# A change to a kernel

A Trainium2 kernel in Tile. Each change is traced through the code before it is run; then its result is given, and at the end why.

## The inputs

From the reference program:

~~~python
D_MODEL = 1024
BATCH = 1
SEQ = 512
DEPTH = 2
CHUNK = 64
QBLOCK = 128
N_A = DEPTH // 2
N_B = DEPTH - N_A
FOX_HEADS = 16
FOX_HEAD_DIM = 64
FOX_WIDTH = FOX_HEADS * FOX_HEAD_DIM
MLA_HEADS = 16
MLA_NOPE = 128
MLA_ROPE = 64
MLA_V = 128
KV_LORA = 256
Q_LORA = 768
ROPE_THETA = 10000.0
D_FF = 2816
CONV_W = 3
EPS = 1e-6
N_EVEN = (DEPTH + 1) // 2
N_ODD = DEPTH // 2
NSA_HEADS = 8
HEAD_DIM = 64
KV_GROUPS = 2
HEADS_PER_GROUP = NSA_HEADS // KV_GROUPS
N_BRANCH = 3
CMP_BLOCK = 32
CMP_STRIDE = 16
CMP_HIDDEN = 128
SEL_BLOCK = 64
SEL_TOPK = 8
WINDOW = 512
Q_BLOCK = 128
FORCE_BONUS = 1e4
NEG = -1e30
POOL_WIDTH = D_MODEL // 2
POOL_WINDOWS = (2, 4, 8, 16)
POOL_GROUPS = len(POOL_WINDOWS)
POOL_GROUP_DIM = POOL_WIDTH // POOL_GROUPS
NSA_WIDTH = NSA_HEADS * HEAD_DIM
KV_WIDTH = KV_GROUPS * HEAD_DIM
GATE_WIDTH = NSA_HEADS * N_BRANCH
IN_WIDTH = NSA_WIDTH + N_BRANCH * 2 * KV_WIDTH + GATE_WIDTH + POOL_WIDTH
MIX_WIDTH = NSA_WIDTH + POOL_WIDTH
CONV_WIDTH = 31
def setup_inputs(seed=0):
    out = dict(first_inputs(seed))
    for name, value in second_inputs(seed + 1).items():
        if name != "x":
            out[name + "_2"] = value
    return out
def setup_inputs(seed=0):
    import zlib
    import numpy as np
    out = dict(_drawn_inputs(seed))
    spreads = {}
    factors = {'fox_norm': 8.0,
     'kv_in_norm': 8.0,
     'kv_norm': 8.0,
     'mla_norm': 8.0,
     'q_norm': 8.0,
     'ffn_norm': 4.072,
     'ffn_conv_b': 8.0,
     'cmp_pos_k_2': 22.455,
     'conv_b_pw1_2': 5.916,
     'conv_b_dw_2': 3.107,
     'conv_ln_b_2': 6.224,
     'conv_b_pw2_2': 3.853}
    for name, (base, spread) in spreads.items():
        noise = np.random.default_rng([zlib.crc32(name.encode()), seed]).standard_normal(out[name].shape)
        drawn = base * np.exp(spread * noise) if base else spread * noise
        out[name] = __import__('jax').numpy.asarray(drawn.astype(out[name].dtype))
    for name, factor in factors.items():
        out[name] = (out[name] * factor).astype(out[name].dtype)
    return out
~~~

## The kernel

This version passes the check below. Parts that the changes do not touch are left out, as marked.

~~~python
from contextlib import ExitStack
import numpy as np
import concourse.bass as bass
import concourse.tile as tile
from concourse import mybir
from concourse._compat import with_exitstack
F32 = mybir.dt.float32
F32R = mybir.dt.float32r
AF = mybir.ActivationFunctionType
OP = mybir.AluOpType
AX = mybir.AxisListType
PSUM = bass.MemoryType.PSUM
P = 128
T = 512
D = 1024
NC8 = D // P
NQ = T // P
FF = 2816
HF = FF // P
RAW = 1024
NEGM = -1e30
EPS = 1e-6
_INS = [
# ... lines 24 to 30 left out
_VECS = {}
def _blocks(w, col_sets):
    k = w.shape[0] // P
    r = w.reshape(k, P, w.shape[1])
    return np.ascontiguousarray(
        np.stack([r[:, :, c].transpose(1, 0, 2).reshape(P, -1) for c in col_sets])
    )
def _cols(*starts, n=P):
    return np.concatenate([np.arange(s, s + n) for s in starts])
def _pad_rows(a, rows=P):
    out = np.zeros((rows, a.shape[1]), a.dtype)
    out[: a.shape[0]] = a
    return out
def _lay_out(i):
    g = {n: np.asarray(i[n]) for n in _INS}
    o = {}
    o["xt"] = np.ascontiguousarray(g["x"][0].T.reshape(NC8, P, T).transpose(1, 0, 2).reshape(P, -1))
    vec = []
    at = 0
    def add(name, a):
        nonlocal at
        _VECS[name] = (at, a.shape[1])
        at += a.shape[1]
        vec.append(_pad_rows(a))
    def fm(v):
        return v.reshape(-1, P).T
    add("fox_norm", fm(g["fox_norm"][0]))
    add("kv_in", fm(g["kv_in_norm"]))
# ... lines 59 to 83 left out
    def per_tile(w):
        return _blocks(w, [_cols(m * P) for m in range(w.shape[1] // P)])
    def pairs(w, half):
        return _blocks(w, [_cols(j * P + s) for j in range(half // P) for s in (0, half)])
    w = g["w_fox_in"][0]
    o["fox_qk"] = pairs(w[:, : 2 * D], D)
# ... lines 90 to 133 left out
    o["mix_p"] = np.concatenate([_blocks(mo[512 + h * 256 : 768 + h * 256], [_cols(b * T, n=T) for b in range(2)]) for h in range(2)])
    o["pw1"] = pairs(g["conv_w_pw1_2"][0], D)
    o["pw2"] = per_tile(g["conv_w_pw2_2"][0])
    q = np.arange(P)[:, None]
    c = np.arange(T)[None, :] - 384
    f = np.float32
    o["c_ident"] = np.eye(P, dtype=f)
    o["c_causal"] = np.where(c <= q, 0.0, NEGM).astype(f)
    o["c_chunk"] = np.where(c < (q // 64 + 1) * 64, 0.0, NEGM).astype(f)
    o["c_alibi"] = np.stack(
        [np.where(c <= q, f(2.0 ** -(h + 1)) * (c - q).astype(f), NEGM).astype(f) for h in range(8)]
    )
    inv = f(10000.0) ** (-np.arange(0, 64, 2, dtype=f) / f(64))
    ang = (np.arange(T, dtype=f)[:, None] * inv[None, :]).astype(f)
    cs, sn = np.cos(ang).T, np.sin(ang).T
    o["c_rope"] = np.ascontiguousarray(
        np.concatenate([np.tile(cs, (4, 1)), np.concatenate([-sn, sn, -sn, sn])], axis=1).astype(f)
    )
    n = np.arange(32)[None, None, :]
    t = (np.arange(NQ)[None, :, None] * P + np.arange(P)[:, None, None])
    dist = t - (n * 16 + 31)
    ok = (dist >= 0) & (n < 31)
    o["c_cmp"] = np.concatenate(
        [np.where(ok, -dist.astype(f), 256.0 * NEGM).reshape(P, -1), (t[:, :, 0] >= 31).astype(f)], axis=1
    ).astype(f)
    o["c_inv"] = np.tile(
        np.concatenate([1.0 / np.minimum(np.arange(16) + 1.0, wd) for wd in (2, 4, 8, 16)])[None], (P, 1)
    ).astype(f)
    return o
PRIO_DMA = 300
PRIO_W = 100
FOX_NS = 2100.0
MLA_NS = 4000.0
NSA_NS = 900.0
def NORM(V, G):
    return G
CONV_V = 0.65
CONV_ON = [(0, "g"), (1, "v"), (2, "g"), (3, "v"), (4, "g"), (5, "v"), (6, "p"), (7, "p")]
EDGE = 1.0
class _Fill:
    def __init__(self, due=0.0):
        self.q = []
        self.due = 0.0
        self.left = due
    def push(self, name, gen, at=None):
        self.q.insert(len(self.q) if at is None else at, (name, gen))
    def run(self, ns):
        self.due += ns
        while self.q and self.due > 0:
            try:
                step = next(self.q[0][1])
                self.due -= step
                self.left -= step
            except StopIteration:
                self.q.pop(0)
        if not self.q:
            self.due = 0.0
    def share(self, part):
        self.run(max(self.left, 0.0) * part)
    def _all(self, gen):
        for step in gen:
            self.left -= step
    def need(self, name):
        while any(n == name for n, _ in self.q):
            self._all(self.q.pop(0)[1])
    def drain(self):
        while self.q:
            self._all(self.q.pop(0)[1])
@with_exitstack
def _body(ctx, tc, a, out, stop=None):
    nc = tc.nc
    V, S, G, PE = nc.vector, nc.scalar, nc.gpsimd, nc.tensor
    cp = ctx.enter_context(tc.tile_pool(name="cp", bufs=1))
    wp = ctx.enter_context(tc.tile_pool(name="wp", bufs=3))
    xp = ctx.enter_context(tc.tile_pool(name="xp", bufs=1))
    tp = ctx.enter_context(tc.tile_pool(name="tp", bufs=1))
    ps = ctx.enter_context(tc.tile_pool(name="ps", bufs=8, space=PSUM))
    def phase(name):
        return tc.tile_pool(name=name, bufs=1, reuse_waits="tile")
    def bank(name="acc"):
        return ps.tile([P, T], F32, tag="ps", name=name)
    nvec = a["vecs"].shape[1]
    vecs = cp.tile([P, nvec], F32, name="vecs")
    x = xp.tile([P, NC8, T], F32, name="x")
    xs = [xp.tile([P, NC8, T], F32R, name="xs" + s) for s in "hl"]
    ident = cp.tile([P, P], F32, name="ident")
    nc.sync.dma_start(vecs[:, :NC8], a["vecs"][:, :NC8])
    def load_x():
        for c in range(NC8):
            nc.sync.dma_start(x[:, c], a["xt"][:, c * T : (c + 1) * T])
            if c == 1:
                yield
        nc.sync.dma_start(ident, a["c_ident"])
        nc.sync.dma_start(vecs[:, NC8:], a["vecs"][:, NC8:])
        yield
    ones = cp.tile([P, P], F32, name="ones")
    G.memset(ones, 1.0)
    mhalf = cp.tile([P, NQ], F32, name="mhalf")
    G.memset(mhalf, -0.5)
    def vec(name, j, rows=P):
        o = _VECS[name][0] + j
        return vecs[:rows, o : o + 1]
    def bc(t):
        return t.bitcast(F32)
    def split(hi, lo, src, scale=None):
        if scale is None:
            S.copy(hi, src)
            V.tensor_sub(lo, src, bc(hi))
        else:
            S.activation(hi, src, AF.Copy, scale=scale)
            V.scalar_tensor_tensor(lo, src, scale, bc(hi), op0=OP.mult, op1=OP.subtract)
    def load(src, k):
        n = src.shape[-1]
        with tc.high_priority(offset=PRIO_DMA):
            raw = wp.tile([P, RAW], F32, tag="raw", name="raw", bufs=3)
            nc.sync.dma_start(raw[:, :n], src)
        with tc.high_priority(offset=PRIO_W):
            hi = wp.tile([P, RAW], F32R, tag="hi", name="hi")
            lo = wp.tile([P, RAW], F32R, tag="lo", name="lo")
            split(hi[:, :n], lo[:, :n], raw[:, :n])
        return [z[:, :n].rearrange("p (k c) -> p k c", k=k) for z in (hi, lo)]
    def mm3(acc, lh, ll, rh, rl, first, last):
        PE.matmul(acc, lh, rh, start=first, stop=False)
        PE.matmul(acc, lh, rl, start=False, stop=False)
        PE.matmul(acc, ll, rh, start=False, stop=last)
    STEP = 3 * 216.0
    def lin(acc, w, act, ks, cols, first=True, last=True, w0=0):
        wh, wl = w
        ah, al = act
        for n, k in enumerate(ks):
            mm3(acc, wh[:, k - w0, cols], wl[:, k - w0, cols], ah[:, k], al[:, k],
                first and n == 0, last and n == len(ks) - 1)
            yield STEP
    def go(gen):
        for _ in gen:
            pass
    def sl(m, n=P):
        return slice(m * n, (m + 1) * n)
    class Stats:
        def __init__(self):
            self.s = None
        def add(self, src, on=None, scale=1.0):
            sq = tp.tile([P, T], F32, name="sq", tag="sq", bufs=3)
            if on is None:
                S.activation(sq, src, AF.Square, scale=scale)
            else:
                on.tensor_mul(sq, src, src)
            if self.s is None:
                self.s = tp.tile([P, T], F32, name="ssum", tag="sq", bufs=3)
                G.tensor_copy(self.s, sq)
            else:
                G.tensor_add(self.s, self.s, sq)
        def sums(self):
            pt = bank("pst")
            for i in range(NQ):
                PE.matmul(pt[:, i : i + 1], self.s[:, sl(i)], ones[:, 0:1], start=True, stop=True)
            return pt[:, :NQ]
    def rsqrt(dst, src, n, eps):
        v = tp.tile([P, NQ], F32, name="var", tag="var", bufs=2)
        V.tensor_scalar(v, src, 1.0 / n, eps, op0=OP.mult, op1=OP.add)
        G.tensor_tensor(dst, v, mhalf, op=OP.pow)
    def spread(r, pool, name):
        dg = tp.tile([P, T], F32, name="dg", tag="sq", bufs=3)
        for i in range(NQ):
            V.tensor_scalar(dg[:, sl(i)], ident, r[:, i : i + 1], None, op0=OP.mult)
        pr = bank("pr")
        PE.matmul(pr, ones, dg, start=True, stop=True)
        rb = pool.tile([P, T], F32, name=name, tag=name)
        S.copy(rb, pr)
        return rb
    class Norm:
        def __init__(self, st, n, pool, name, tiles=2):
            self.st, self.n, self.pool, self.name = st, n, pool, name
            self.left = tiles
            self.put_off = []
            self.t = self.b = None
        def step(self):
            if self.t is None:
                self.t = self.pool.tile([P, NQ], F32, name=self.name + "t", tag=self.name + "t", bufs=2)
                self.square(self.t)
            elif self.b is None:
                self.b = spread(self.t, self.pool, self.name)
                for f in self.put_off:
                    f()
                self.put_off = []
        def square(self, t):
            rsqrt(t, self.st.sums(), self.n, EPS)
        def tick(self):
            self.left -= 1
            if self.left <= 0:
                self.step()
        def after(self, f):
            if self.b is None:
                self.put_off.append(f)
            else:
                f()
        def force(self):
            self.step()
            self.step()
    def hl(pool, n, name, bufs=1):
        return [pool.tile([P, n, T], F32R, name=name + s, tag=name + s, bufs=bufs) for s in "hl"]
    rp = ctx.enter_context(tc.tile_pool(name="rp", bufs=1))
    def split_x(gname, dst=None, st=None, square_on=None):
        dst = dst or xs
        for c in range(NC8):
            split(dst[0][:, c], dst[1][:, c], x[:, c], vec(gname, c))
            if st is not None:
                st.add(x[:, c], square_on)
    def norm_in(gname, square_on=None):
        st = Stats()
        split_x(gname, None, st, square_on)
        return Norm(st, D, rp, "r")
    def add_x(c, acc):
        V.tensor_add(x[:, c], x[:, c], acc)
    def out_proj(name, act, nk, per, blocks, b0=0, k0=0, late=False):
        ah, al = [z[:, k0 : k0 + nk] for z in act]
        for b in range(0, blocks, 2):
            tiles = []
            for bb in (b, b + 1):
                w = load(a[name][b0 + bb], nk)
                for m in range(per):
                    tiles.append((bank(), w, sl(m), bb * per + m))
                    if not late:
                        acc = tiles[-1][0]
                        yield from lin(acc, w, (ah, al), range(nk), sl(m))
                        add_x(bb * per + m, acc)
            if late:
                for ks in (range(nk - 1), range(nk - 1, nk)):
                    for acc, w, cols, m in tiles:
                        yield from lin(acc, w, (ah, al), ks, cols, ks[0] == 0, ks[-1] == nk - 1)
                        if ks[-1] == nk - 1:
                            add_x(m, acc)
    own = [slice(0, 64), slice(64, P)]
    def stack_q(f, s, name, pool):
        t = pool.tile([P, T], F32R, name=name, tag=name)
        S.copy(t[own[s]], f[own[s]])
        V.tensor_sub(t[own[1 - s]], f[own[s]], bc(t[own[s]]))
        return t
    def stack_k(f, s, ka, kl):
        S.copy(ka[own[s]], f[own[s]])
        V.tensor_copy(ka[own[1 - s]], f[own[s]])
        V.tensor_sub(kl[own[s]], f[own[s]], bc(ka[own[s]]))
    class Head:
        def __init__(self, pool, score, mask, scale, value, done, rows_scale=None, po=None):
            self.__dict__.update(locals())
        def scores(self):
            pool = self.pool
            nm = pool.tile([P, NQ], F32, name="nm", tag="nm", bufs=3)
            sm = pool.tile([P, NQ], F32, name="sm", tag="sm", bufs=3)
            self.p = []
            for i in range(NQ):
                n = P * (i + 1)
                acc = bank("sc")
                self.score(acc[:, :n], i, n)
                lg = pool.tile([P, n], F32, name=f"lg{i}", tag=f"lg{i}", bufs=2)
                V.tensor_tensor_reduce(out=lg, in0=acc[:, :n], in1=self.mask[:, T - n :], scale=-self.scale,
                                       scalar=3e38, op0=OP.add, op1=OP.min, accum_out=nm[:, i : i + 1])
                S.activation(lg, lg, AF.Exp, bias=nm[:, i : i + 1], scale=-1.0, accum_out=sm[:, i : i + 1])
                self.p.append(lg)
            rc = pool.tile([P, NQ], F32, name="rc", tag="rc", bufs=3)
            V.reciprocal(rc, sm)
            if self.rows_scale is not None:
                V.tensor_mul(rc, rc, self.rows_scale)
            for i in range(NQ):
                NORM(V, G).tensor_scalar(self.p[i], self.p[i], rc[:, i : i + 1], None, op0=OP.mult)
        def transposes(self):
            self.pt = []
            for j in range(NQ):
                n = T - P * j
                pt = bank("pt")
                for i in range(j, NQ):
                    PE.transpose(pt[:, sl(i - j)], self.p[i][:, sl(j)], ident)
                ph = self.pool.tile([P, n], F32R, name=f"ph{j}", tag=f"ph{j}")
                pl = self.pool.tile([P, n], F32R, name=f"pl{j}", tag=f"pl{j}")
                split(ph, pl, pt[:, :n])
                self.pt.append((ph, pl))
        def values(self):
            po = self.po or [bank("po"), True]
            for j in range(NQ):
                vh, vl = self.value(j)
                mm3(po[0][:, P * j :], vh, vl, *self.pt[j], po[1] and j == 0, self.done is not None and j == NQ - 1)
            po[1] = False
            if self.done is not None:
                self.done(po[0])
    def pipeline(prep, n, fill):
        hs = [prep(0)]
        weight = [EDGE if t < 2 or t >= n else 1.0 for t in range(n + 2) for _ in range(3)]
        weight[-1] = 0.0
        for t in range(n + 2):
            for part in range(3):
                here = weight.pop(0)
                fill.share(here / max(here + sum(weight), 1.0))
                if part == 0 and t < n:
                    hs[t].scores()
                if part == 1:
                    if t + 1 < n:
                        hs.append(prep(t + 1))
                    if t >= 2:
                        hs[t - 2].values()
                if part == 2 and 1 <= t <= n:
                    hs[t - 1].transposes()
    def fox():
        with ExitStack() as es:
            pool = es.enter_context(phase("f_x"))
            cm = pool.tile([P, T], F32, name="cm")
            nc.sync.dma_start(cm, a["c_causal"])
            qb = [pool.tile([P, T], F32R, name=f"qb{s}") for s in range(2)]
            kb = [pool.tile([P, T], F32R, name=f"kb{s}") for s in range(2)]
            for s in range(2):
                G.memset(bc(qb[s]), 0.0)
                G.memset(bc(kb[s]), 0.0)
                G.memset(bc(qb[s][64 - 64 * s : 66 - 64 * s]), 1.0)
            vs, fs = {}, {}
            o = hl(pool, 8, "o")
            cum = pool.tile([16, 2, T], F32R, name="cum")
            wf = load(a["fox_f"][0], NC8)
            next(x_loads)
            w0 = load(a["fox_qk"][0], NC8)
            next(x_loads)
            w1 = load(a["fox_qk"][1], NC8)
            norm = norm_in("fox_norm", V)
            accs = [bank("pf"), bank("pq"), bank("pk")]
            for k in range(NC8):
                for acc, w, m in zip(accs, (wf, w0, w1), (16, P, P)):
                    mm3(acc[:m], w[0][:, k, :m], w[1][:, k, :m], xs[0][:, k], xs[1][:, k], k == 0, k == NC8 - 1)
            norm.step()
            def forget():
                z = pool.tile([16, T], F32, name="z", tag="qf", bufs=4)
                z2 = pool.tile([16, T], F32, name="z2", tag="qf", bufs=4)
                V.tensor_mul(z, accs[0][:16], norm.b[:16])
                V.tensor_scalar(z, z, vec("b_f", 0, 16), -1.0, op0=OP.add, op1=OP.mult)
                S.activation(z2, z, AF.Abs)
                S.activation(z2, z2, AF.Exp, scale=-1.0)
                S.activation(z2, z2, AF.Ln, bias=1.0)
                V.scalar_tensor_tensor(z, z, 0.0, z2, op0=OP.max, op1=OP.add)
                V.tensor_tensor_scan(out=z2, data0=z, data1=z, initial=0.0, op0=OP.add, op1=OP.bypass)
                V.tensor_copy(cum[:, 0], z2)
                V.tensor_sub(cum[:, 1], z2, bc(cum[:, 0]))
            def qk_out(p, m, acc):
                f = pool.tile([P, T], F32, name="qf", tag="qf", bufs=4)
                if m == 0:
                    fs[p] = [f]
                    V.scalar_tensor_tensor(f, acc, 0.125, norm.b, op0=OP.mult, op1=OP.mult)
                else:
                    fs[p].append(f)
                    V.tensor_mul(f, acc, norm.b)
            norm.after(forget)
            norm.after(lambda: qk_out(0, 0, accs[1]))
            norm.after(lambda: qk_out(0, 1, accs[2]))
            def v_task(c):
                v = vs[c] = [pool.tile([P, NQ, 256], F32R, name="v" + s, tag="v" + s, bufs=2) for s in "hl"]
                acv = [bank("pv") for _ in range(NQ)]
                for kh in range(2):
                    wh, wl = load(a["fox_v"][c * 2 + kh], 4)
                    for i in range(NQ):
                        for k in range(4):
                            kk = kh * 4 + k
                            mm3(acv[i][:, :256], xs[0][:, kk, sl(i)], xs[1][:, kk, sl(i)], wh[:, k],
                                wl[:, k], kk == 0, kk == 7)
                            yield STEP / 2
                    norm.tick()
                for i in range(NQ):
                    split(v[0][:, i], v[1][:, i], acv[i][:, :256], norm.t[:, i : i + 1])
            def qk_task(p):
                for m in range(2):
                    w = load(a["fox_qk"][2 * p + m], NC8)
                    acc = bank("pq")
                    yield from lin(acc, w, xs, range(NC8), sl(0))
                    qk_out(p, m, acc)
            fill = _Fill(7 * 16 * STEP + 3 * 16 * STEP + 32 * STEP)
            go(v_task(0))
            norm.force()
            for p in range(1, 8):
                fill.push(("qk", p), qk_task(p))
                if p % 2 == 0:
                    fill.push(("v", p // 2), v_task(p // 2))
                if p == 6:
                    fill.push("out0", out_proj("fox_out", o, 4, 2, 4))
            def prep(h):
                p, s = divmod(h, 2)
                fill.need(("qk", p))
                f = fs[p]
                rw = own[s]
                qa = stack_q(f[0], s, f"qa{s}", pool)
                V.tensor_copy(qb[s][rw], f[0][rw])
                ka = pool.tile([P, T], F32R, name=f"ka{s}", tag=f"ka{s}")
                stack_k(f[1], s, ka, kb[s])
                e0 = 64 - 64 * s
                nc.sync.dma_start(bc(kb[s][e0 : e0 + 2]), bc(cum[h : h + 1]))
                def score(acc, i, n):
                    PE.matmul(acc, qa[:, sl(i)], ka[:, :n], start=True, stop=False)
                    PE.matmul(acc, qb[s][:, sl(i)], kb[s][:, :n], start=False, stop=True)
                def value(j):
                    fill.need(("v", p // 2))
                    return [z[:, j, sl(p % 2)] for z in vs[p // 2]]
                def done(po):
                    split(o[0][rw, p], o[1][rw, p], po[rw])
                return Head(pool, score, cm, 1.0, value, done)
            pipeline(prep, 16, fill)
            fill.drain()
            go(out_proj("fox_out", o, 4, 2, 4, 4, 4, True))
    def ffn(wi, wo, gname, convw, l):
        with phase(wi) as pool:
            norm = norm_in(gname)
            hs = hl(pool, HF, "h")
            ys = {}
            def evict(t, acc):
                j, m = divmod(t, 2)
                y = ys[m] = pool.tile([P, T], F32, name=f"y{m}", tag=f"y{m}", bufs=2)
                if convw:
                    u = pool.tile([P, T], F32, name="u", tag="u", bufs=2)
                    V.tensor_mul(u, acc, norm.b)
                    jj = j + HF * m
                    S.activation(y, u, AF.Identity, scale=vec(f"cw{l}2", jj), bias=vec(f"cb{l}", jj))
                    for sh in (1, 2):
                        V.scalar_tensor_tensor(y[:, sh:], u[:, : T - sh], vec(f"cw{l}{2 - sh}", jj), y[:, sh:],
                                               op0=OP.mult, op1=OP.add)
                else:
                    V.tensor_mul(y, acc, norm.b)
                if m == 1:
                    g, v = ys[0], ys[1]
                    S.activation(g, g, AF.Silu)
                    V.tensor_mul(g, g, v)
                    split(hs[0][:, j], hs[1][:, j], g)
# ... lines 558 to 569 left out
    def conv_ffn(l):
        ffn(f"ffn_in{l}", f"ffn_out{l}", f"ffn_norm{l}", True, l)
    def swiglu(l):
        ffn(f"swi_in{l}", f"swi_out{l}", f"ffn2_{l}", False, l)
    def mla():
        with ExitStack() as es:
# ... lines 576 to 578 left out
            kra = kp.tile([P, T], F32R, name="kra")
            krl = [kp.tile([P, T], F32R, name=f"krl{s}") for s in range(2)]
            for s in range(2):
                G.memset(bc(krl[s]), 0.0)
            cm = kp.tile([P, T], F32, name="cm")
            nc.sync.dma_start(cm, a["c_chunk"])
            cr = kp.tile([P, T], F32, name="cr")
            sr = kp.tile([P, T], F32, name="sr")
            def tables(rb):
                for n, t in enumerate((cr, sr)):
                    nc.sync.dma_start(t, a["c_rope"][:, sl(n, T)])
                    V.tensor_mul(t, t, rb)
            def rotate(acc, pool, rows=P):
                sw = pool.tile([P, T], F32, name="sw", tag="qf", bufs=2)
                for b in range(0, rows, 64):
                    S.copy(sw[b : b + 32], acc[b + 32 : b + 64])
                    S.copy(sw[b + 32 : b + 64], acc[b : b + 32])
                t1 = pool.tile([P, T], F32, name="t1", tag="t1", bufs=2)
                V.tensor_mul(t1[:rows], acc[:rows], cr[:rows])
                V.tensor_mul(sw[:rows], sw[:rows], sr[:rows])
                V.tensor_add(t1[:rows], t1[:rows], sw[:rows])
                return t1
            with phase("m_x") as pool:
                xk = hl(pool, NC8, "xk")
# ... lines 603 to 607 left out
                def low(acc, m, st, dst, gname):
                    f = pool.tile([P, T], F32, name="ckv", tag="qf", bufs=2)
                    V.tensor_mul(f, acc, norm.b)
                    st.add(f)
                    split(dst[0][:, m], dst[1][:, m], f, vec(gname, m))
                def rope_k(acc):
                    tables(norm.b)
                    f = rotate(acc, pool, 64)
                    stack_k(f, 0, kra, krl[0])
                    V.tensor_copy(krl[1][64:], bc(krl[0][:64]))
# ... lines 618 to 637 left out
            pool = es.enter_context(phase("m_a"))
            o = xs
            vs, qk, fr = {}, {}, {}
            def v_task(c):
                wh, wl = load(a["uv"][c], 2)
                v = vs[c] = [pool.tile([P, NQ, 256], F32R, name="v" + s, tag="v" + s, bufs=2) for s in "hl"]
                for i in range(NQ):
                    acc = bank("pv")
                    for k in range(2):
                        mm3(acc[:, :256], lat[0][:, k, sl(i)], lat[1][:, k, sl(i)], wh[:, k], wl[:, k],
                            k == 0, k == 1)
                        yield STEP / 2
                    split(v[0][:, i], v[1][:, i], acc[:, :256], nl.t[:, i : i + 1])
            def r_task(p):
                w = load(a["uqr"][p], 6)
                acc = bank("pq")
                yield from lin(acc, w, qlat, range(6), sl(0))
                def out():
                    fr[p] = rotate(acc, pool)
                nq.after(out)
                nq.tick()
            def h_task(h):
                w = load(a["uqk"][h], 8)
                res = qk[h] = {}
                def out(nm, acc, r):
                    f = pool.tile([P, T], F32, name="qf", tag="qf", bufs=2)
                    V.tensor_mul(f, acc, r.b)
                    for z in "hl":
                        res[nm + z] = pool.tile([P, T], F32R, name=nm + z, tag=nm + z, bufs=2)
                    split(res[nm + "h"], res[nm + "l"], f)
                for nm, act, n, r, c in (("q", qlat, 6, nq, 0), ("k", lat, 2, nl, 6)):
                    acc = bank("pq")
                    yield from lin(acc, [z[:, c : c + n] for z in w], act, range(n), sl(0))
                    nq.after(lambda nm=nm, acc=acc, r=r: out(nm, acc, r))
                    nq.tick()
            fill = _Fill(16 * 8 * STEP + 8 * (6 + 4) * STEP + 3 * 32 * STEP)
            for h in range(16):
                if h % 2 == 0:
                    fill.push(("r", h // 2), r_task(h // 2))
                fill.push(("h", h), h_task(h))
                if h % 2 == 0:
                    fill.push(("v", h // 2), v_task(h // 2))
            later = {}
            def prep(h):
                p, s = divmod(h, 2)
                fill.need(("r", p))
                nq.force()
                qr = stack_q(fr[p], s, f"qr{s}", pool)
                def score(acc, i, n):
                    fill.need(("h", h))
                    qh, ql, kh, kl = [qk[h][z] for z in ("qh", "ql", "kh", "kl")]
                    mm3(acc, qh[:, sl(i)], ql[:, sl(i)], kh[:, :n], kl[:, :n], True, False)
                    PE.matmul(acc, qr[:, sl(i)], kra[:, :n], start=False, stop=False)
                    PE.matmul(acc, qr[:, sl(i)], krl[s][:, :n], start=False, stop=True)
                def value(j):
                    fill.need(("v", p))
                    return [z[:, j, sl(s)] for z in vs[p]]
                def done(po):
                    c = h % 8
                    if h >= 8:
                        fill.need(("o", h // 4 - 2))
                    split(o[0][:, c], o[1][:, c], po)
                    if h % 4 == 3:
                        n = h // 4
                        late = out_proj("mla_out", o, 4, 2, 4, 4 * n, 4 * (n % 2), n == 3)
                        if n == 3:
                            fill.drain()
                            go(late)
                        else:
                            fill.push(("o", n), late, 1)
                return Head(pool, score, cm, 192.0 ** -0.5, value, done)
            pipeline(prep, 16, fill)
            fill.drain()
    def nsa():
        with ExitStack() as es:
            kp = es.enter_context(phase("n_k"))
            o = hl(kp, 4, "o")
            qs = {}
            ka = {(b, g): kp.tile([P, T], F32R, name=f"ka{b}{g}") for b in range(2) for g in range(2)}
            kl = {(b, g): kp.tile([P, T], F32R, name=f"kl{b}{g}") for b in range(2) for g in range(2)}
# ... lines 718 to 720 left out
            vs = [kp.tile([P, NQ, 256], F32R, name="v" + s) for s in "hl"]
            gates = kp.tile([P, NQ, 24], F32, name="gates")
            ccmp = kp.tile([P, NQ * 32 + NQ], F32, name="ccmp")
            nc.sync.dma_start(ccmp, a["c_cmp"])
            cinv = kp.tile([P, 64], F32, name="cinv")
            nc.sync.dma_start(cinv, a["c_inv"])
            kcs = [kp.tile([P, 64], F32R, name="kc" + s) for s in "hl"]
            G.memset(bc(kcs[1]), 0.0)
            vcs = [kp.tile([P, 4, P], F32R, name="vc" + s) for s in "hl"]
            for s in range(2):
                G.memset(bc(vcs[s]), 0.0)
            pcs = [kp.tile([P, 2, T], F32R, name="pc" + s) for s in "hl"]
            gg = kp.tile([P, NC8], F32, name="gg")
# ... lines 734 to 741 left out
            r1 = kp.tile([P, NQ], F32, name="r1")
            def square(t):
                rsqrt(r1, st1.sums(), D, EPS)
                m2 = tp.tile([P, NQ], F32, name="m2", tag="m2")
                V.tensor_mul(m2, st2.sums(), r1)
                V.tensor_mul(m2, m2, r1)
                rsqrt(t, m2, D, EPS)
                V.tensor_mul(t, t, r1)
            norm.square = square
            def residual():
                rb1 = spread(r1, kp, "r1b")
                for c in range(NC8):
                    V.scalar_tensor_tensor(x[:, c], x[:, c], vec("final", c), rb1, op0=OP.mult, op1=OP.mult)
            with phase("n_x") as pool:
                w2 = pool.tile([P, P], F32, name="w2")
                nc.sync.dma_start(w2, a["cw2"][0])
                w2h = pool.tile([P, 2, P], F32R, name="w2h")
                w2l = pool.tile([P, 2, P], F32R, name="w2l")
                for d in range(2):
                    split(w2h[:, :, own[d]], w2l[:, :, own[d]], w2.rearrange("p (s d) -> p s d", s=2))
                def c_proj(m):
# ... lines 763 to 765 left out
                    def out():
                        bl = pool.tile([P, 16, 2, 32], F32, name="bl")
                        for g in range(2):
                            kst = pool.tile([P, T + 16], F32, name="kst", tag="kst")
# ... lines 770 to 772 left out
                            V.tensor_mul(kst[64:, : T - 1], acc[rw, 1:], norm.b[rw, 1:])
                            o_ = _VECS["pos_k" if m == 0 else "pos_v"][0]
                            for n0 in range(2):
                                cc = sl(n0, 8)
# ... lines 777 to 779 left out
                        bh[m] = pool.tile([P, 16, 64], F32R, name="bh", tag="bh", bufs=2)
                        bo[m] = pool.tile([P, 16, 64], F32R, name="bo", tag="bo", bufs=2)
# ... lines 782 to 785 left out
                def c_mlp(m):
# ... lines 787 to 793 left out
                    hd = pool.tile([P, 64], F32, name="hd")
                    S.activation(hd, ph[:, :64], AF.Gelu_apprx_tanh)
                    if m == 0:
                        hh = pool.tile([P, 64], F32R, name="hh")
                        ho = pool.tile([P, 64], F32R, name="ho")
# ... lines 799 to 804 left out
                    else:
                        hh = pool.tile([P, 2, 4, 32], F32R, name="hh4")
                        ho = pool.tile([P, 2, 4, 32], F32R, name="ho4")
# ... lines 808 to 817 left out
                def q_proj(m):
                    w = load(a["nsa_q"][m], NC8)
                    acc = bank("pq")
                    yield from lin(acc, w, xs, range(NC8), sl(0))
                    f = pool.tile([P, T], F32, name="qf", tag="qf", bufs=2)
                    V.scalar_tensor_tensor(f, acc, 0.125, norm.b, op0=OP.mult, op1=OP.mult)
                    for g in range(2):
                        qs[g, m] = stack_q(f, g, f"q{g}{m}", kp)
                def vg_proj():
                    accs = [bank("pv") for _ in range(NQ)]
                    for kb_, nk in ((0, 3), (1, 3), (2, 2)):
                        wh, wl = load(a["nsa_vg"][kb_] if kb_ < 2 else a["nsa_vh"][0], nk)
                        for i in range(NQ):
                            for k in range(nk):
# ... lines 832 to 839 left out
                def k_proj(m):
                    w = load(a["nsa_k"][m], NC8)
                    acc = bank("pk")
                    yield from lin(acc, w, xs, range(NC8), sl(0))
                    f = pool.tile([P, T], F32, name="qf", tag="qf", bufs=2)
                    V.tensor_mul(f, acc, norm.b)
                    for g in range(2):
                        stack_k(f, g, ka[m, g], kl[m, g])
                for gen in (c_proj(0), c_proj(1), vg_proj(), q_proj(0), q_proj(1), c_mlp(0), q_proj(2), c_mlp(1), q_proj(3),
                            k_proj(0), k_proj(1)):
                    go(gen)
                residual()
            pool = es.enter_context(phase("n_a"))
            po2 = hl(pool, 2, "po")
            def u_task(gi):
# ... lines 855 to 857 left out
                u = tp.tile([P, T], F32, name="u", tag="sq", bufs=3)
                V.tensor_mul(u, acc, norm.b)
                cur = u
                for st in range(gi + 1):
                    sh = 1 << st
                    nx = tp.tile([P, T], F32, name="nx", tag="sq", bufs=3)
# ... lines 864 to 867 left out
                hd = pool.tile([P, 16], F32, name="hd")
# ... lines 869 to 871 left out
                dh = pool.tile([P, T], F32R, name="dh", tag="dh")
                dl = pool.tile([P, T], F32R, name="dl", tag="dl")
# ... lines 874 to 876 left out
            def y_task(gi):
                pw = load(a["pool_w"][gi], 1)
                acc = bank("py")
                mm3(acc, pw[0][:, 0], pw[1][:, 0], *uu[gi], True, True)
                split(po2[0][:, gi % 2], po2[1][:, gi % 2], acc, vec("pool_scale", gi))
                yield STEP
            clg, csm = {}, {}
            def cmp_scores(g):
# ... lines 885 to 890 left out
                lg = clg[g] = pool.tile([P, NQ * 4, 32], F32, name=f"lg{g + 2}", tag=f"lg{3}", bufs=2)
# ... lines 892 to 896 left out
                mx = pool.tile([P, NQ * 4], F32, name="cmx", tag="cmx")
# ... lines 898 to 900 left out
                sm = pool.tile([P, NQ, 4], F32, name="csm", tag="csm")
# ... lines 902 to 906 left out
            def cmp_t(g):
                pt = bank("pt")
                for i in range(NQ):
                    PE.transpose(pt[:, sl(i)], clg[g][:, 4 * i : 4 * i + 4].rearrange("p r n -> p (r n)"), ident)
                split(pcs[0][:, g], pcs[1][:, g], pt)
            fill = _Fill(4 * 8 * STEP + 4 * STEP + 32 * STEP)
            for name in ("u0", "u1", "y0", "u2", "y1", "u3", "p0", "y2", "y3", "p1"):
                n = int(name[1])
                fill.push(name, u_task(n) if name[0] == "u" else y_task(n) if name[0] == "y" else
                          out_proj("mix_p", po2, 2, 4, 2, 2 * n, 0, n == 1))
            heads = [(r, g, b) for r in range(4) for g in range(2) for b in range(2)]
            state = {}
            def prep(t):
                r, g, b = heads[t]
                h = g * 4 + r
                if b == 0:
                    bias = state["bias", h] = pool.tile([P, T], F32, name="abias", tag="abias", bufs=2)
                    nc.sync.dma_start(bias, a["c_alibi"][h])
                def score(acc, i, n):
                    PE.matmul(acc, qs[g, r][:, sl(i)], ka[b, g][:, :n], start=True, stop=False)
                    PE.matmul(acc, qs[g, r][:, sl(i)], kl[b, g][:, :n], start=False, stop=True)
                def value(j):
                    if b == 0 and j == 0:
                        mm3(state[h][0], vcs[0][:, r], vcs[1][:, r], pcs[0][:, g], pcs[1][:, g], True, False)
                    return [z[:, j, sl(b)] for z in vs]
                def done(po):
                    split(o[0][own[g], r], o[1][own[g], r], po[own[g]])
                hd = Head(pool, score, state["bias", h], 1.0, value, done if b else None, gates[:, :, h * 3 + 1 + b])
                base = hd.values
                def values():
                    if b == 0:
                        state[h] = [bank("po"), False]
                    hd.po = state[h]
                    base()
                hd.values = values
                return hd
            cmp_scores(0)
            fill.run(4000.0)
            cmp_scores(1)
            fill.run(4000.0)
            cmp_t(0)
            cmp_t(1)
            pipeline(prep, 16, fill)
            fill.drain()
            go(out_proj("mix_o", o, 4, 2, 4, late=True))
    def conformer():
        with ExitStack() as es:
            zp = es.enter_context(phase("c_z"))
            zc = zp.tile([P, NC8, T], F32, name="zc")
            cmean = zp.tile([P, T], F32, name="cmean")
            s1 = zp.tile([P, T], F32, name="s1")
            d1 = zp.tile([P, T], F32, name="d1")
# ... lines 959 to 961 left out
            with phase("c_x") as pool:
                def conv_vector(j, z):
                    y = zc[:, j]
                    S.activation(y, z, AF.Identity, scale=vec("w_dw", j * 31 + 30), bias=vec("b_dw", j))
                    for k in range(30):
                        sh = 30 - k
                        V.scalar_tensor_tensor(y[:, sh:], z[:, : T - sh], vec("w_dw", j * 31 + k), y[:, sh:],
                                               op0=OP.mult, op1=OP.add)
                        yield 660.0
                def conv_pool(j, z):
# ... lines 972 to 974 left out
                    for k in range(33):
                        if k < 30:
                            sh = 30 - k
                            pr = pool.tile([P, T], F32, name="pr", tag="pr", bufs=4)
# ... lines 979 to 984 left out
                def conv_pe(j, z):
                    zh = pool.tile([P, T + 30], F32R, name="zh", tag="zh", bufs=2)
                    zl = pool.tile([P, T + 30], F32R, name="zl", tag="zl", bufs=2)
                    for t in (zh, zl):
                        G.memset(bc(t[:, :30]), 0.0)
                    split(zh[:, 30:], zl[:, 30:], z)
                    acc = bank("pcv")
                    dg = []
                    for k in range(31 + DG):
                        if k < 31:
                            dh = pool.tile([P, P], F32R, name="dh", tag="dh", bufs=DG + 2)
                            dl = pool.tile([P, P], F32R, name="dl", tag="dl", bufs=DG + 2)
                            split(dh, dl, ident, vec("w_dw", j * 31 + k))
                            dg.append((dh, dl))
                        if k >= DG:
                            kk = k - DG
                            mm3(acc, *dg[kk], zh[:, kk : kk + T], zl[:, kk : kk + T], kk == 0, kk == 30)
                            yield STEP
                    S.activation(zc[:, j], acc, AF.Identity, bias=vec("b_dw", j))
                DG = 6
                bg = {"v": _Fill(), "g": _Fill(), "p": _Fill()}
                def beside(gen):
                    for ns in gen:
                        bg["v"].run(ns * CONV_V)
                        bg["g"].run(ns)
                def evict(j, acc, acg):
                    sg = pool.tile([P, T], F32, name="sg", tag="sg", bufs=2)
                    V.tensor_mul(sg, acg, norm.b)
                    S.activation(sg, sg, AF.Sigmoid, bias=vec("b_pw1", 8 + j))
                    z = pool.tile([P, T], F32, name="z", tag="z", bufs=5)
                    V.tensor_mul(z, acc, norm.b)
                    V.scalar_tensor_tensor(z, z, vec("b_pw1", j), sg, op0=OP.add, op1=OP.mult)
                    on = dict(CONV_ON)[j]
                    bg[on].push(j, {"v": conv_vector, "g": conv_pool, "p": conv_pe}[on](j, z))
                for j, _ in CONV_ON:
                    accs = []
                    for m in range(2):
                        w = load(a["pw1"][2 * j + m], NC8)
                        accs.append(bank())
                        beside(lin(accs[m], w, xs, range(NC8), sl(0)))
                        norm.tick()
                    norm.after(lambda j=j, accs=accs: evict(j, *accs))
                for _, gen in bg["p"].q:
                    beside(gen)
                bg["v"].drain()
                bg["g"].drain()
            pool = es.enter_context(phase("c_y"))
            order = [j for j, _ in CONV_ON]
            for n, j in enumerate(order[:-1]):
                if n == 0:
                    continue
                V.tensor_add(s1, zc[:, order[0]] if n == 1 else s1, zc[:, j])
            pm = bank("pm")
            PE.matmul(pm, ones, s1, start=True, stop=True)
            S.activation(cmean, pm, AF.Copy, scale=1.0 / (D - P))
            st = Stats()
            for n, j in enumerate(order):
                V.tensor_sub(zc[:, j], zc[:, j], cmean)
                st.add(zc[:, j])
                if n:
                    V.tensor_add(d1, zc[:, order[0]] if n == 1 else d1, zc[:, j])
            rt = pool.tile([P, NQ], F32, name="lnt")
            dt = pool.tile([P, NQ], F32, name="lnd")
            d2 = pool.tile([P, NQ], F32, name="lnd2")
            pd = bank("pd")
            for i in range(NQ):
                PE.matmul(pd[:, i : i + 1], d1[:, sl(i)], ones[:, 0:1], start=True, stop=True)
            V.tensor_scalar(dt, pd[:, :NQ], 1.0 / D, None, op0=OP.mult)
            V.tensor_mul(d2, dt, dt)
            sq = st.sums()
            V.scalar_tensor_tensor(d2, sq, 1.0 / D, d2, op0=OP.mult, op1=OP.subtract)
            rsqrt(rt, d2, 1.0, 1e-5)
            V.tensor_mul(dt, dt, rt)
            rb = spread(rt, pool, "lnr")
            db = spread(dt, pool, "lndr")
            for c in range(NC8):
                V.tensor_mul(zc[:, c], zc[:, c], rb)
                V.tensor_sub(zc[:, c], zc[:, c], db)
                S.activation(zc[:, c], zc[:, c], AF.Silu, scale=vec("ln_g", c), bias=vec("ln_b", c))
                split(xs[0][:, c], xs[1][:, c], zc[:, c])
            for ms in ((0, 1, 2), (3, 4, 5), (6, 7)):
# ... lines 1066 to 1072 left out
    def final(gname):
        st = Stats()
        for c in range(NC8):
            st.add(x[:, c])
        norm = Norm(st, D, rp, "r")
        norm.force()
        for c in range(NC8):
            V.scalar_tensor_tensor(x[:, c], x[:, c], vec(gname, c), norm.b, op0=OP.mult, op1=OP.mult)
    stages = [fox, lambda: conv_ffn(0), mla, lambda: conv_ffn(1), lambda: None, nsa, lambda: swiglu(0),
              conformer, lambda: swiglu(1), lambda: final("final2")]
    lo, hi_ = stop or (0, len(stages))
    x_loads = load_x()
    if lo:
        for _ in x_loads:
# ... lines 1087 to 1091 left out
def kernel(**inputs):
# ... lines 1093 to 1096 left out
    aps = {
        n[3:]: nc.dram_tensor(n, v.shape, mybir.dt.from_np(v.dtype), kind="ExternalInput").ap()
        for n, v in arrays.items()
    }
    out = nc.dram_tensor("out_t", (P, NC8 * T), F32, kind="ExternalOutput").ap()
# ... lines 1102 to 1104 left out
    y = np.asarray(r.results[0]["out_t"])
    return np.ascontiguousarray(y.reshape(P, NC8, T).transpose(2, 1, 0).reshape(1, T, D))
~~~

## The check

Each version is built for the chip and then run in the instruction-level simulator with its race detector on. The run must end, and the outputs must be finite and agree with the reference within bounds. A version can fail by a data race, a semaphore race, a deadlock, NaN or inf, wrong values, a read of memory that it has not written, or a refusal by the build. The simulator fills memory that was never written with NaN and refuses most reads of bytes that still belong to an earlier tile. Tile gives a tile its slot at its first write; tiles of one tag take their slots in the order in which the code first writes them, while other ready work may be reordered; a deadlock over slots is found when the kernel is built.

## Change 1, to the kernel above

~~~diff
--- before.py
+++ after.py
@@ -169,32 +169,37 @@
     return G
 CONV_V = 0.65
 CONV_ON = [(0, "g"), (1, "v"), (2, "g"), (3, "v"), (4, "g"), (5, "v"), (6, "p"), (7, "p")]
-EDGE = 1.0
+EDGE = 2.0
 class _Fill:
     def __init__(self, due=0.0):
         self.q = []
         self.due = 0.0
         self.left = due
-    def push(self, name, gen, at=None):
-        self.q.insert(len(self.q) if at is None else at, (name, gen))
+        self.done = {"prep": 0, "scores": 0, "values": 0}
+    def push(self, name, gen, at=None, gate=None):
+        self.q.insert(len(self.q) if at is None else at, (name, gen, gate))
     def run(self, ns):
         self.due += ns
         while self.q and self.due > 0:
+            _, gen, gate = self.q[0]
+            if gate and self.done[gate[0]] < gate[1]:
+                break
             try:
-                step = next(self.q[0][1])
+                step = next(gen)
                 self.due -= step
                 self.left -= step
             except StopIteration:
                 self.q.pop(0)
-        if not self.q:
-            self.due = 0.0
+        else:
+            return
+        self.due = 0.0
     def share(self, part):
         self.run(max(self.left, 0.0) * part)
     def _all(self, gen):
         for step in gen:
             self.left -= step
     def need(self, name):
-        while any(n == name for n, _ in self.q):
+        while any(t[0] == name for t in self.q):
             self._all(self.q.pop(0)[1])
     def drain(self):
         while self.q:
@@ -417,6 +422,7 @@
                 self.done(po[0])
     def pipeline(prep, n, fill):
         hs = [prep(0)]
+        fill.done["prep"] = 1
         weight = [EDGE if t < 2 or t >= n else 1.0 for t in range(n + 2) for _ in range(3)]
         weight[-1] = 0.0
         for t in range(n + 2):
@@ -425,11 +431,14 @@
                 fill.share(here / max(here + sum(weight), 1.0))
                 if part == 0 and t < n:
                     hs[t].scores()
+                    fill.done["scores"] = t + 1
                 if part == 1:
                     if t + 1 < n:
                         hs.append(prep(t + 1))
+                        fill.done["prep"] = t + 2
                     if t >= 2:
                         hs[t - 2].values()
+                        fill.done["values"] = t - 1
                 if part == 2 and 1 <= t <= n:
                     hs[t - 1].transposes()
     def fox():
@@ -504,9 +513,9 @@
             go(v_task(0))
             norm.force()
             for p in range(1, 8):
-                fill.push(("qk", p), qk_task(p))
+                fill.push(("qk", p), qk_task(p), gate=("prep", 2 * (p - 1)))
                 if p % 2 == 0:
-                    fill.push(("v", p // 2), v_task(p // 2))
+                    fill.push(("v", p // 2), v_task(p // 2), gate=("values", 2 * (p - 2)))
                 if p == 6:
                     fill.push("out0", out_proj("fox_out", o, 4, 2, 4))
             def prep(h):
@@ -673,10 +682,10 @@
             fill = _Fill(16 * 8 * STEP + 8 * (6 + 4) * STEP + 3 * 32 * STEP)
             for h in range(16):
                 if h % 2 == 0:
-                    fill.push(("r", h // 2), r_task(h // 2))
-                fill.push(("h", h), h_task(h))
+                    fill.push(("r", h // 2), r_task(h // 2), gate=("prep", h - 2))
+                fill.push(("h", h), h_task(h), gate=("scores", h - 1))
                 if h % 2 == 0:
-                    fill.push(("v", h // 2), v_task(h // 2))
+                    fill.push(("v", h // 2), v_task(h // 2), gate=("values", h - 2))
             later = {}
             def prep(h):
                 p, s = divmod(h, 2)
@@ -1024,7 +1033,7 @@
                         beside(lin(accs[m], w, xs, range(NC8), sl(0)))
                         norm.tick()
                     norm.after(lambda j=j, accs=accs: evict(j, *accs))
-                for _, gen in bg["p"].q:
+                for _, gen, _ in bg["p"].q:
                     beside(gen)
                 bg["v"].drain()
                 bg["g"].drain()
~~~

### Trace

1. The diff, hunk by hunk:
- `EDGE` 1.0 → 2.0: changes the `weight` list used by `share` in `pipeline`.
- `_Fill.__init__` adds the dict `done`; `push` stores triples with a `gate`.
- `run` tests the head's gate, breaks on a shut one, and zeroes `due` only after a break.
- `need` reads `t[0]` of a triple.
- `pipeline` writes the counters `prep`, `scores`, `values`.
- `fox` gates `qk_task` (tag `qf`, 4 slots) and `v_task` (tags `vh`/`vl`, 2 slots; 4 PSUM banks while open).
- `mla` gates `r_task` (tag `t1`, 2), `h_task` (tags `qh`, `ql`, `kh`, `kl`, 2) and `v_task` (2).
- `conformer` unpacks triples from `bg["p"].q`.
No instruction, shape or operand is new; only the emission order moves.

2. Do all consumers of the queue accept triples? `_all(self.q.pop(0)[1])` in `need` and `drain` takes index 1, still the generator. `run` unpacks three values. The conformer loop unpacks three, with `gen` in the middle. `if gate and ...` skips None. Parts of `conformer` and `ffn` are left out; every printed user of `.q` is consistent.

3. The `while ... else`. When the queue empties or `due` falls to 0 or below, the `else` returns and `due` stays. On a shut gate the break leads to `self.due = 0.0`. An infinite loop? Each trip either advances a generator, pops, or breaks. A started task cannot be shut out later, because the counters only rise within one `_Fill`.

4. Counters by hand. `prep` is 1 after `prep(0)`, and `t+2` after `prep(t+1)`, so it counts preps emitted. `scores = t+1` counts heads scored. At t = 2, `hs[0].values()` gives `values = 1`; at t = 9, head 7 gives 8; at t = 17, head 15 gives 16. All three are plain counts.

5. Fox, tag `qf`. `qk_task(p)` writes two tiles and four slots exist, so it reuses the slots of `fs[p-2]` (for p = 1, those of `z`, `z2`, whose readers are emitted in `forget`). `fs[p-2]` is read by `prep(2p-4)` and `prep(2p-3)`. The gate is `("prep", 2 * (p - 1))`, met exactly once `prep(2p-3)` is emitted: p = 2 needs 2, p = 4 needs 6, p = 7 needs 12. Can `need` force one early? `prep(2p)` calls `fill.need(("qk", p))` with the count at 2p, above 2p-2. Closed for both paths.

6. Fox, tags `vh`/`vl`. `v_task(c)` with c = p//2 reuses the slots of `vs[c-2]`, read by heads 4c-8 to 4c-5. The gate is 2(p-2) = 4c-4 values. For c = 2 it is 4, so heads 0..3 are done. For c = 3 it is 8, so heads 0..7 are done. Forced path: the order is qk1, qk2, v1, qk3, qk4, v2, qk5, qk6, v3, out0, qk7. `prep(10)` at t = 9 forces v2 when values = 7 ≥ 4. `prep(14)` at t = 13 forces v3 when values = 11 ≥ 8. No early writer exists.

7. Does the heavier `EDGE` let `out0` read `o` before heads 0..7 write it? `out0` has no gate and reads `z[:, 0:4]`, filled by `done` of heads 0..7. It stands behind v3, which opens only at values = 8, and the forced pop at t = 13 comes later still. So the read of unwritten `o` that faster filling could have caused is shut off by v3's gate.

8. MLA, `r_task(p)`. `fr[p]` takes one of two `t1` slots, that of `fr[p-2]`, last read by `prep(2p-3)`. The gate with h = 2p is `("prep", h - 2)`, i.e. 2p-2, which matches. At h = 0 the gate is -2 and open. Forced by `prep(2p)` the count is 2p.

9. MLA, `h_task(h)`. `qk[h]` reuses `qk[h-2]`, read in `score` of head h-2. Gate `("scores", h - 1)` means heads 0..h-2 are scored: h = 2 needs 1, h = 15 needs 14. `score` forces it with the count at h. `v_task(p)` reuses `vs[p-2]`, read up to head 2p-3; gate 2p-2. It stands before h task 2p+1, forced at t = 2p+1 part 0, when values = 2p-1. That is enough.

10. MLA insertion `fill.push(("o", n), late, 1)`. Could a later `need(("o", ...))` drag a gated task past its gate? At t = 5, `prep(6)` has popped through r3, so the head is h6 or something later and o0 goes right behind it. `scores(7)` at t = 7 needs h7, so o0 is gone before head 8's `done` at t = 10. o1 enters at t = 9 and is gone by `scores(11)`; head 12 finalises at t = 14. o2 enters at t = 13 and leaves by `scores(15)`; the last head drains and runs its own projection. Thus `xs` columns 0..3 are not overwritten before their projection is emitted, and no gate is bypassed by this route.

11. Slot deadlock over PSUM? A suspended fox `v_task` holds 4 of 8 banks. `scores`, `transposes` and `values` each take a bank and emit its evacuation before the next, leaving room. The queue runs one task at a time and `need` finishes the head first, so two suspended tasks never hold weights together. The late four-bank `out_proj` comes after `drain()`. In NSA, `state[h]` holds one bank over two heads, and the non-late `out_proj` of `p0` adds one; `p1` is late and opens eight banks from the queue, which this count does not cover.

12. Starvation by a shut gate? Deferred work is taken by `need` before its reader, and `fill.drain()` ends each pipeline. In NSA nothing is gated and FIFO order keeps `p0` before `y2`, which rewrites `po2` index 0.

13. Conformer: `bg["v"]` and `bg["g"]` now keep `due` while empty. The pop on `StopIteration` happens only with `due > 0`, so the retained value is never below the former zero. Convolutions are therefore emitted no later than before, at most in a burst, and the five `z` slots free no later in emission order. Does an early convolution read an unwritten `z`? `evict` writes `z` before `bg[on].push`. The body of `conv_pool` is left out; its `pr` tiles (4 slots) are created inside that one generator, whose own order is unchanged.

14. Weighing: arithmetic per output is the same, and additions into `x` by `out_proj` touch separate columns or keep queue order. The riskiest access is `out0` reading `o` in fox under the larger early share; `gate=("values", 2 * (p - 2))` on v3, which stands ahead of it, closes it. Slot reuses are each matched by an exact gate count. The forecast is a pass, with small doubt over the scheduler's response to bursts in the conformer.

Verdict before the run: it passes the check (chance of passing: 92 in 100).

### Result

The version passed the check.

## Why change 1 passed

A near version deadlocked:

~~~text
DeadlockException: Deadlock detected!
Tile qr1_6882 (needed by I-6883, InstTensorCopy from kernel.py::369) is waiting for a slot of tag 'qr1' (without tag= or offset=, a tile's tag is its name) of pool 'm_a' (bufs=1); all of that tag's slots are held by qr1_6554.
Tile vh_6351 (needed by I-6360, InstActivation from kernel.py::243) is waiting for a slot of tag 'vh' (without tag= or offset=, a tile's tag is its name) of pool 'm_a' (bufs=2); all of that tag's slots are held by vh_5925, vh_6138.
Tile sw_6532 (needed by I-6533, InstTensorCopy from kernel.py::594) is waiting for a slot of tag 'qf' of pool 'm_a' (bufs=2); all of that tag's slots are held by qf_6414, qf_6457.
[cut]
~~~

From that version to this one (the hunks that bear on the fault; 3 others are left out):

~~~diff
--- before.py
+++ after.py
@@ -170,5 +170,5 @@
 CONV_V = 0.65
 CONV_ON = [(0, "g"), (1, "v"), (2, "g"), (3, "v"), (4, "g"), (5, "v"), (6, "p"), (7, "p")]
-EDGE = 3.0
+EDGE = 2.0
 class _Fill:
     def __init__(self, due=0.0):
@@ -176,17 +176,22 @@
         self.due = 0.0
         self.left = due
-    def push(self, name, gen, at=None):
-        self.q.insert(len(self.q) if at is None else at, (name, gen))
+        self.done = {"prep": 0, "scores": 0, "values": 0}
+    def push(self, name, gen, at=None, gate=None):
+        self.q.insert(len(self.q) if at is None else at, (name, gen, gate))
     def run(self, ns):
         self.due += ns
         while self.q and self.due > 0:
+            _, gen, gate = self.q[0]
+            if gate and self.done[gate[0]] < gate[1]:
+                break
             try:
-                step = next(self.q[0][1])
+                step = next(gen)
                 self.due -= step
                 self.left -= step
             except StopIteration:
                 self.q.pop(0)
-        if not self.q:
-            self.due = 0.0
+        else:
+            return
+        self.due = 0.0
     def share(self, part):
         self.run(max(self.left, 0.0) * part)
@@ -418,4 +423,5 @@
     def pipeline(prep, n, fill):
         hs = [prep(0)]
+        fill.done["prep"] = 1
         weight = [EDGE if t < 2 or t >= n else 1.0 for t in range(n + 2) for _ in range(3)]
         weight[-1] = 0.0
@@ -426,9 +432,12 @@
                 if part == 0 and t < n:
                     hs[t].scores()
+                    fill.done["scores"] = t + 1
                 if part == 1:
                     if t + 1 < n:
                         hs.append(prep(t + 1))
+                        fill.done["prep"] = t + 2
                     if t >= 2:
                         hs[t - 2].values()
+                        fill.done["values"] = t - 1
                 if part == 2 and 1 <= t <= n:
                     hs[t - 1].transposes()
@@ -674,8 +683,8 @@
             for h in range(16):
                 if h % 2 == 0:
-                    fill.push(("r", h // 2), r_task(h // 2))
-                fill.push(("h", h), h_task(h))
+                    fill.push(("r", h // 2), r_task(h // 2), gate=("prep", h - 2))
+                fill.push(("h", h), h_task(h), gate=("scores", h - 1))
                 if h % 2 == 0:
-                    fill.push(("v", h // 2), v_task(h // 2))
+                    fill.push(("v", h // 2), v_task(h // 2), gate=("values", h - 2))
             later = {}
             def prep(h):
~~~

The fragile place is MLA's value tiles. Tags `vh` and `vl` have two slots, so `v_task(p)` needs those of `vs[p-2]`, last read by `values()` of head 2p-3. The near version pushed `v_task(h // 2)` with no gate and used `EDGE = 3.0`. The first six parts then receive 18/75 of the fill work, against 12/64 with 2.0, so `run` could emit a third value task before the readers of the first. Its message shows this: `vh_6351` waits while `vh_5925` and `vh_6138` hold both slots. Likely `qr1_6882` and `sw_6532` are stuck behind it, since their numbers are later; the cut message does not print the whole cycle.

In the passing version `gate=("values", h - 2)` stops `run` at that task until `done["values"]` reaches 2p-2, which means heads 0 to 2p-3 are emitted. `need` ignores gates, but forces this task no earlier than trip 2p+1, when the count is 2p-1. The gates on `r_task` and `h_task` match `t1` and the q/k tags in the same way. The deciding rule, from the task's statement of Tile and the message, is that first writes of one tag follow code order, so a writer emitted ahead of its slot's last reader can close a cycle. The new gates with `EDGE = 3.0`, and 2.0 without them, were not run.

On a chip. No chip run of this version is shown, and a pass in the simulator leaves that open.

The trace in hindsight. The forecast was right. Step 9 decided it: it matched the MLA `v_task` gate 2p-2 to the last reader, head 2p-3, and checked the forced path at 2p-1. That is the tag the near version deadlocked on. Steps 5, 6 and 8 recount correctly, as does the `o0` insertion in step 10. Step 14 ranked fox's `out0` as the riskiest access; the near run's message points to the MLA slots instead, which step 9 had already closed. Step 13 left `conv_pool` open because its lines are left out; the pass settles the doubt about conformer bursts for the build and simulator only.

To carry over. When background work is emitted earlier into a pipeline with rotating tags, count for each tag which head last reads the slot to be reused, and check that both the gated path and the forced `need` path emit that reader first.
